# A change to a kernel

A Trainium2 kernel in Tile. Each change is traced through the code before it is run; then its result is given, and at the end why.

## The inputs

From the reference program:

~~~python
D_MODEL = 1024
BATCH = 1
SEQ = 512
DEPTH = 1
HEAD_DIM = 64
RWKV_HEADS = 8
RWKV_WIDTH = RWKV_HEADS * HEAD_DIM
ATT_Q_HEADS = 8
ATT_KV_HEADS = 2
ATT_GROUP = ATT_Q_HEADS // ATT_KV_HEADS
ATT_WIDTH = ATT_Q_HEADS * HEAD_DIM
KV_WIDTH = ATT_KV_HEADS * HEAD_DIM
WINDOW = 128
BLOCK = 128
DECAY_LORA = 32
ICLR_LORA = 32
GATE_LORA = 96
D_FF = 2816
N_BRANCH = 2
RMS_EPS = 1e-6
GN_EPS = 64e-5
RWKV_COLS = 3 * RWKV_WIDTH + DECAY_LORA + ICLR_LORA + GATE_LORA
ATT_COLS = ATT_WIDTH + 2 * KV_WIDTH
GATE_COLS = N_BRANCH * D_MODEL
IN_COLS = RWKV_COLS + ATT_COLS + GATE_COLS
kernel_name = "rwkv7_swa_sink_macaron_hybrid"
_first_inputs = setup_inputs
_narrow_inputs = setup_inputs
~~~

The reference program's inputs, by name, type and shape:

~~~text
x: float32 [1, 512, 1024]
ffn1_norm: float32 [1, 1024]
ffn1_w_gate: float32 [1, 1024, 2816]
ffn1_w_up: float32 [1, 1024, 2816]
ffn1_w_down: float32 [1, 2816, 1024]
mix_norm: float32 [1, 1024]
w_in: float32 [1, 1024, 4512]
rwkv_mu: float32 [1, 1696]
rwkv_w0: float32 [1, 512]
rwkv_w_lora_up: float32 [1, 32, 512]
rwkv_a0: float32 [1, 512]
rwkv_a_lora_up: float32 [1, 32, 512]
rwkv_g_lora_up: float32 [1, 96, 512]
rwkv_k_k: float32 [1, 512]
rwkv_k_a: float32 [1, 512]
rwkv_r_k: float32 [1, 8, 64]
rwkv_ln_w: float32 [1, 512]
rwkv_ln_b: float32 [1, 512]
attn_q_norm: float32 [1, 64]
attn_k_norm: float32 [1, 64]
attn_sinks: float32 [1, 8]
w_branch_rwkv: float32 [1, 512, 1024]
w_branch_attn: float32 [1, 512, 1024]
w_out: float32 [1, 1024, 1024]
ffn2_norm: float32 [1, 1024]
ffn2_w_gate: float32 [1, 1024, 2816]
ffn2_w_up: float32 [1, 1024, 2816]
ffn2_w_down: float32 [1, 2816, 1024]
final_norm: float32 [1, 1024]
~~~

## The kernel

This version passes the check below. Parts that the changes do not touch are left out, as marked.

~~~python
from contextlib import ExitStack, contextmanager
import concourse.bass as bass
import concourse.tile as tile
from concourse import mybir
from concourse._compat import with_exitstack
from concourse.masks import make_identity
F32 = mybir.dt.float32
F32R = mybir.dt.float32r
U8 = mybir.dt.uint8
AF = mybir.ActivationFunctionType
ALU = mybir.AluOpType
AX = mybir.AxisListType
P = 128
T = 512
RW = 512
D = 1024
KT = D // P
DFF = 2816
FT = DFF // P
GROUPS = ((0, 8), (8, 8), (16, 6))
PAIRS = (set(range(2, 22, 2)), set(range(0, 22, 2)))
SUMS = (1, 1, 1, 1)
HT = T // 2
HD = 64
C = 64
NCH = T // C
NB = T // P
DECAY = 0.6065306597126334
RMS_EPS = 1e-6
GN_EPS = 64e-5
NEG = -1.0e30
PITCH = 4 * (16 * C + 16)
TINY = 1.0e-24
COL_R, COL_K, COL_V, COL_L = 0, 512, 1024, 1536
COL_Q, COL_AK, COL_AV, COL_GR, COL_GA = 1696, 2208, 2336, 2464, 3488
WU = 512
WB = {"a": (4, 4, 4), "b": (3, 3, 3)}
JOBS = ("k0 r0 v0 k1 r1 v1 K V q0 k2 r2 v2 q1 k3 r3 v3 q2 q3 "
        + " ".join([f"g{c}" for c in range(16)] + [f"b{c}" for c in range(8)])).split()
RATIO = 0.65
LUMP = 1280.0
XS = (1, 3, 5, 7)
LATE = 6
GEV = 0
AHEAD = 4
LOE = (1,)
WSUM = 1200.0
HOP = 900.0
class InOrder:
    def __init__(self, tc, engine):
        self.tc, self.engine = tc, engine
    def __getattr__(self, name):
        f = getattr(self.engine, name)
        return lambda *a, **k: self.tc.keep_in_program_order(f(*a, **k))
class Counted:
    def __init__(self, pe):
        self.pe, self.clock = pe, 0.0
    def matmul(self, out, lhsT, rhs, **k):
        self.pe.matmul(out, lhsT=lhsT, rhs=rhs, **k)
        self.clock += 4 * max(_free(lhsT) / 2, _free(rhs)) / 2.4
    def transpose(self, out, in_, ident):
        self.pe.transpose(out, in_, ident)
        self.clock += 2 * _free(in_) / 2.4
def interleave(lanes, pe, dense):
    ready = [0.0] * len(lanes)
    live = list(range(len(lanes)))
    credit = 0.0
    while live:
        i = next((i for i in live if ready[i] <= pe.clock), None)
        if i is None:
# ... lines 71 to 73 left out
        before = pe.clock
# ... lines 75 to 79 left out
        ready[i] = pe.clock + wait
        while credit >= LUMP:
            d = next(dense, 0.0)
            credit = credit - d if d else 0.0
def _free(a):
    n = 1
    for d in a.shape[1:]:
        n *= d
    return n
@with_exitstack
def hybrid_layer_kernel(
    ctx: ExitStack,
    tc: tile.TileContext,
    x, ffn1_norm, ffn1_w_gate, ffn1_w_up, ffn1_w_down, mix_norm, w_in,
    rwkv_mu, rwkv_w0, rwkv_w_lora_up, rwkv_a0, rwkv_a_lora_up, rwkv_g_lora_up,
    rwkv_k_k, rwkv_k_a, rwkv_r_k, rwkv_ln_w, rwkv_ln_b,
    attn_q_norm, attn_k_norm, attn_sinks,
    w_branch_rwkv, w_branch_attn, w_out,
    ffn2_norm, ffn2_w_gate, ffn2_w_up, ffn2_w_down, final_norm,
    out,
    dbg=None,
):
    nc = tc.nc
    v, s, g, pe, dma = nc.vector, nc.scalar, nc.gpsimd, nc.tensor, nc.sync
    ALLP = slice(0, P)
    const = ctx.enter_context(tc.tile_pool(name="const", bufs=1))
    big = ctx.enter_context(tc.tile_pool(name="big", bufs=1))
    wpool = ctx.enter_context(tc.tile_pool(name="wpool", bufs=4))
    gp = ctx.enter_context(tc.tile_pool(name="gp", bufs=1))
    dram = ctx.enter_context(tc.tile_pool(name="dram", bufs=1, space=bass.MemoryType.DRAM))
    cur = {}
    ps = ctx.enter_context(tc.tile_pool(name="ps", bufs=4, space=bass.MemoryType.PSUM))
    def debug(name, ap):
        if dbg is not None and name in dbg:
            dma.dma_start(out=dbg[name], in_=ap)
    BUFS = {"g": 10, "w": 10, "t": 4, "hl": 4, "sm": 2, "fs": 2, "pt": 2, "AR": 3, "UV": 2, "GT": 2, "X": 2, "Zq": 2, "GI": 2,
            "bv": 2, "qn": 2, "S": 3, "tb": 2, "gt": 1, "xt": 4, "th": 4, "tl": 4, "rq": 2, "rd": 2, "Z": 2, "YT": 2, "W": 2, "h": 16, "wx": 5, "mg": 16, "o": 2}
    def slot(tag="g", shape=(P, T), dtype=F32, name=None):
        pool = gp if tag in ("g", "t", "hl", "sm", "fs", "gt") else cur["x" if tag in ("xt", "th", "tl") else "p"]
        return pool.tile(list(shape), dtype, tag=tag, name=name or tag, bufs=BUFS.get(tag, 1))
    @contextmanager
    def phase(name, which="p"):
        with tc.tile_pool(name=name, bufs=1) as p_:
            cur[which] = p_
            yield
    def psmm(st="a"):
        return ps.tile([P, T], F32, tag="mm" + st, name="mm", bufs=1)
    def pssm(st="a"):
        return ps.tile([P, T], F32, tag="sm" + st, name="sm", bufs=3)
    def load_raw(src, nk, nc_, st):
        raw = wpool.tile([P, WU], F32, tag="wr" + st, name="wr", bufs=WB[st][0])
        dma.dma_start(out=raw[:, :nk * nc_].rearrange("p (k c) -> p k c", c=nc_), in_=src)
        return raw
    def split_w(raw, nk, nc_, st, e=None):
        n = nk * nc_
        nb = WB[st]
        hi = wpool.tile([P, WU], F32R, tag="wh" + st, name="wh", bufs=nb[1])
        lo = wpool.tile([P, WU], F32R, tag="wl" + st, name="wl", bufs=nb[2])
        s.copy(out=hi[:, :n], in_=raw[:, :n])
        (e or v).tensor_tensor(out=lo[:, :n], in0=raw[:, :n], in1=hi[:, :n].bitcast(F32), op=ALU.subtract)
        return (hi[:, :n].rearrange("p (k c) -> p k c", c=nc_),
                lo[:, :n].rearrange("p (k c) -> p k c", c=nc_))
    def load_cols(w, c0, ncols, k0=0, k1=KT, st="a", raws=None, e=None):
        r = []
        view = None if raws else w.rearrange("(k p) c -> p k c", p=P)
        step = WU // ncols
        for k in range(k0, k1, step):
            n = min(step, k1 - k)
            raw = raws.pop(0) if raws else load_raw(view[:, k:k + n, c0:c0 + ncols], n, ncols, st)
            hi, lo = split_w(raw, n, ncols, st, e)
            r += [(hi[:, i, :], lo[:, i, :]) for i in range(n)]
        return r
    def mm3(acc, lhs, rhs, first=True, last=True):
        n = len(lhs)
        for k in range(n):
            (ah, al), (bh, bl) = lhs[k], rhs[k]
            pe.matmul(acc, lhsT=ah, rhs=bh, start=(first and k == 0), stop=False)
            pe.matmul(acc, lhsT=ah, rhs=bl, start=False, stop=False)
            pe.matmul(acc, lhsT=al, rhs=bh, start=False, stop=(last and k == n - 1))
    def split(src, hi, lo):
        s.copy(out=hi, in_=src)
        v.tensor_tensor(out=lo, in0=src, in1=hi.bitcast(F32), op=ALU.subtract)
    ident = const.tile([P, P], F32, name="ident")
    make_identity(nc, ident)
    ones = const.tile([P, P], F32, name="ones")
    g.memset(ones, 1.0)
    bones_ = slot("t")[:, 0:P]
    g.memset(bones_, 0.0)
    g.memset(bones_[0:HD, 0:HD], 1.0)
    g.memset(bones_[HD:P, HD:P], 1.0)
    bones = const.tile([P, P], F32R, name="bones")
    g.tensor_copy(out=bones, in_=bones_)
    eps_rms = const.tile([P, 1], F32, name="eps_rms")
    g.memset(eps_rms, RMS_EPS)
    ffn1 = phase("ffn1"), phase("ffn1x", "x")
    for p_ in ffn1:
        p_.__enter__()
    xv = x[0].rearrange("(b p) d -> p b d", p=P)
    fn1 = slot("fn1", (P, P))
    dma.dma_start(out=fn1[0:KT, :], in_=ffn1_norm[0].rearrange("(n p) -> n p", p=P))
    xtok = []
    first = {}
    def load_x(j):
        t_ = slot("xt", (P, NB, 2 * P))
        dma.dma_start(out=t_, in_=xv[:, :, j * 2 * P:(j + 1) * 2 * P])
        xtok.append(t_)
    def load_first(which, w, u, st):
        view = w.rearrange("(k p) c -> p k c", p=P)
        first.setdefault(which, []).append(load_raw(view[:, 4 * u:4 * u + 4, 0:P], 4, P, st))
    load_x(0)
    load_first("g", ffn1_w_gate[0], 0, "a")
    load_x(1)
    load_first("u", ffn1_w_up[0], 0, "b")
    load_x(2)
    load_x(3)
    load_first("g", ffn1_w_gate[0], 1, "a")
    load_first("u", ffn1_w_up[0], 1, "b")
    vps = pssm()
    pe.transpose(vps[:, 0:KT], fn1[0:KT, :], ident[0:KT, 0:KT])
    fn1c = const.tile([P, KT], F32, name="fn1c")
    v.tensor_copy(out=fn1c, in_=vps[:, 0:KT])
    xT = [slot("g", name="xT") for k in range(KT)]
    x1d = dram.tile([D, T], F32, name="x1d")
    xh = [big.tile([P, T], F32R, name=f"xh{k}") for k in range(KT)]
    xl = [big.tile([P, T], F32R, name=f"xl{k}") for k in range(KT)]
    xhl = list(zip(xh, xl))
    rs = big.tile([P, T], F32, name="rs")
    def gain_split(k, src, gcol):
        a = s.activation(xh[k], src, AF.Copy, scale=gcol)
        return a, v.scalar_tensor_tensor(out=xl[k], in0=src, scalar=gcol, in1=xh[k].bitcast(F32),
                                         op0=ALU.mult, op1=ALU.subtract)
    ssq_acc = {}
    def ssq_add(k, src, e=None):
        sq = slot("t")
        s.activation(sq, src, AF.Square)
        if k == 0:
            ssq_acc["t"] = sq
        else:
            o = slot("t")
            e = e or (v if k in (1, 3, 5, 7) else g)
            e.tensor_tensor(out=o, in0=ssq_acc["t"], in1=sq, op=ALU.add)
            ssq_acc["t"] = o
    def newton(var, y0, o, tag="t", add=None):
        t_ = slot(tag)
        s.activation(t_, y0, AF.Square)
        if add is None:
            v.tensor_tensor(out=t_, in0=var, in1=t_, op=ALU.mult)
        else:
            v.scalar_tensor_tensor(out=t_, in0=var, scalar=add, in1=t_, op0=ALU.add, op1=ALU.mult)
        v.scalar_tensor_tensor(out=o, in0=t_, scalar=-3.0, in1=y0, op0=ALU.add, op1=ALU.mult)
    def rs_finish():
        p_ = pssm()
        pe.matmul(p_, lhsT=ones, rhs=ssq_acc["t"], start=True, stop=True)
        var = slot("t")
        s.activation(var, p_, AF.Identity, scale=1.0 / D, bias=eps_rms)
        y0 = slot("t")
        s.activation(y0, var, AF.Abs_reciprocal_sqrt)
        m_ = slot("t")
        newton(var, y0, m_)
        v.tensor_scalar(out=rs, in0=m_, scalar1=-0.5, scalar2=None, op0=ALU.mult)
    pe, v, s = (InOrder(tc, e) for e in (nc.tensor, nc.vector, nc.scalar))
    pgu = [pssm("a"), pssm("b")]
    wgu = [[], []]
    def first_split(j):
        wgu[j] += load_cols(None, 0, P, 0, 4, st="ab"[j], raws=first["gu"[j]])
    def first_mm(k):
        for j in (0, 1):
            mm3(pgu[j], wgu[j][k:k + 1], xhl[k:k + 1], first=(k == 0), last=(k + 1 == KT))
    def keep(k, p_):
        if k in XS:
            s.copy(out=xT[k], in_=p_)
        else:
            v.tensor_copy(out=xT[k], in_=p_)
    kept = []
    for k in range(KT):
        p_ = (psmm if k % 4 < 2 else pssm)("ab"[k % 2])
        for b in range(NB):
            pe.transpose(p_[:, b * P:(b + 1) * P], xtok[k // 2][:, b, (k % 2) * P:(k % 2 + 1) * P], ident)
        started = gain_split(k, p_, fn1c[:, k:k + 1])
        if k in (0, 3):
            first_split(0)
# ... lines 261 to 263 left out
        else:
            kept.append((k, p_))
        if k > 1:
            first_mm(k - 2)
        if k == KT - 1:
            nextw = [load_cols(ffn1_w_gate[0], P, P), load_cols(ffn1_w_up[0], P, P, st="b")]
    for k, p_ in kept:
        keep(k, p_)
    for k in (KT - 2, KT - 1):
        first_mm(k)
    pe, v, s = nc.tensor, nc.vector, nc.scalar
    later = ExitStack()
    for i_ in started:
        later.enter_context(tc.issue_after(i_.ins))
    for k in range(KT):
        ssq_add(k, xT[k], v)
    rs_finish()
    cen = const.tile([P, HD], F32, name="cen")
# ... lines 282 to 284 left out
    gmask = const.tile([P, 6, C], F32, name="gmask")
    g.memset(gmask, 1.0)
    for h in (0, 1):
        sl = gmask[h * HD:(h + 1) * HD]
        for a_, op_ in ((0, ALU.is_gt), (1, ALU.is_gt), (2, ALU.is_ge), (3, ALU.is_ge)):
            g.affine_select(out=sl[:, a_, :], in_=sl[:, a_, :], compare_op=op_, fill=0.0,
                            base=0, channel_multiplier=-1, pattern=[[1, C]])
    mcur = const.tile([P, P], F32, name="mcur")
# ... lines 293 to 295 left out
    pprev = const.tile([P, P], U8, name="pprev")
# ... lines 297 to 301 left out
    negs = const.tile([P, 1], F32, name="negs")
    g.memset(negs, NEG)
    smask = const.tile([P, NCH, C], F32, name="smask")
    g.memset(smask, 1.0)
    g.memset(smask[:, :, 0:1], 0.0)
    ctiny = const.tile([P, 1], F32, name="ctiny")
    g.memset(ctiny, -TINY)
    ctiny2 = const.tile([P, 1], F32, name="ctiny2")
    g.memset(ctiny2, TINY)
    eps_gn = const.tile([P, 1], F32, name="eps_gn")
    g.memset(eps_gn, GN_EPS)
    rows = {}
    vin = slot("vin", (P, P))
    g.memset(vin, 0.0)
    pos = 0
    def add_rows(name, ap, n):
        nonlocal pos
        g.dma_start(out=vin[pos:pos + n, 0:ap.shape[-1]], in_=ap)
        rows[name] = pos
        pos += n
    add_rows("mix_norm", mix_norm[0].rearrange("(n p) -> n p", p=P), 8)
    add_rows("ffn2_norm", ffn2_norm[0].rearrange("(n p) -> n p", p=P), 8)
    add_rows("mu", rwkv_mu[0, 0:1664].rearrange("(n p) -> n p", p=P), 13)
    add_rows("mug", rwkv_mu[:, 1600:1696], 1)
    g.dma_start(out=vin[pos:pos + 1, :].rearrange("p (a b c) -> p a b c", a=2, b=2),
                in_=rwkv_mu[:, 1536:1600].rearrange("p (a c) -> p a c", a=2).unsqueeze(2).broadcast_to([1, 2, 2, 32]))
    pos += 1
    for nm, ap in (("w0", rwkv_w0), ("a0", rwkv_a0), ("k_k", rwkv_k_k), ("k_a", rwkv_k_a),
                   ("ln_w", rwkv_ln_w), ("ln_b", rwkv_ln_b)):
        add_rows(nm, ap[0].rearrange("(n p) -> n p", p=P), 4)
    add_rows("r_k", rwkv_r_k[0].rearrange("(n h) d -> n (h d)", h=2), 4)
    for nm, ap in (("qn", attn_q_norm), ("kn", attn_k_norm)):
        g.dma_start(out=vin[pos:pos + 1, 0:HD], in_=ap)
        g.dma_start(out=vin[pos:pos + 1, HD:P], in_=ap)
        rows[nm] = pos
        pos += 1
    NV = pos
    def block_sums(j, x0, x1, g0, g1):
        a_ = slot("xt", (P, 4, HT))
        t_ = slot("xt", (P, 4, HT))
        lo_, hi_ = slice(0, HT), slice(HT, T)
        v.tensor_tensor(out=a_[:, 0, :], in0=x0[:, hi_], in1=x0[:, lo_], op=ALU.subtract)
        v.tensor_tensor(out=a_[:, 1, :], in0=x1[:, hi_], in1=x1[:, lo_], op=ALU.subtract)
        s.activation(a_[:, 2, :], x0[:, hi_], AF.Copy, scale=g0)
        s.activation(t_[:, 0, :], a_[:, 0, :], AF.Copy, scale=g0)
        for i, (b0, b1) in enumerate(((x1[:, hi_], t_[:, 0, :]), (x1[:, hi_], a_[:, 2, :]), (a_[:, 1, :], t_[:, 0, :]))):
            v.scalar_tensor_tensor(out=t_[:, 1 + i, :], in0=b0, scalar=g1, in1=b1, op0=ALU.mult, op1=ALU.subtract)
        h_ = slot("th", (P, 4, HT), F32R)
        l_ = slot("tl", (P, 4, HT), F32R)
        split(t_, h_, l_)
        return h_, l_
    def ffn_pair(ws, f, tb):
        def b_(c):
            if c < 4:
                return [(tb[j][0][:, c, :], tb[j][1][:, c, :]) for j in range(KT // 2)]
            k, t_ = {4: (0, 0), 5: (1, 0), 6: (1, 1)}[c]
            return [tuple(z[2 * j + k][:, t_ * HT:(t_ + 1) * HT] for z in (xh, xl)) for j in range(KT // 2)]
        raw = []
        for st, w in zip("ab", ws):
            w = w.rearrange("(j k p) c -> p j k c", p=P, k=2)
            q = {}
            for m in (0, 1):
                for k in (0, 1):
                    c = slice((f + m) * P, (f + m + 1) * P)
                    if m == 0:
                        q[m, k] = load_raw(w[:, :, k, c], KT // 2, P, st)
                    else:
                        q[m, k] = slot("wx", (P, WU))
                        dma.dma_start(out=q[m, k].rearrange("p (k c) -> p k c", c=P), in_=w[:, :, k, c])
            raw.append(q)
        def tt(e, o, a, b, op=ALU.add):
            e.tensor_tensor(out=o, in0=a, in1=b, op=op)
        def prod(which, c):
            o = pssm("ab"[cnt[0] % 2])
            cnt[0] += 1
            for j in (0, 1):
                mm3(o[:, j * HT:(j + 1) * HT], parts(which(j), j), b_(c))
            return o
        def parts(r, j):
            h_, l_ = split_w(r, KT // 2, P, "ab"[j])
            return [(h_[:, k, :], l_[:, k, :]) for k in range(KT // 2)]
        cnt = [0]
        E = [(v, g)[n] for n in SUMS]
        x0, x1 = (slot("xt", (P, 2, T)) for _ in (0, 1))
        s1 = slot("g", name="s1")
        p_ = prod(lambda j: raw[j][0, 0], 4)
        s.copy(out=s1, in_=p_)
        p_ = prod(lambda j: raw[j][0, 1], 5)
        tt(v, x0[:, 0], s1, p_)
        S = [slot("wx", (P, WU)) for _ in (0, 1)]
        for j in (0, 1):
            tt(E[0], S[j], raw[j][1, 0], raw[j][1, 1])
        p5 = prod(lambda j: S[j], 0)
        for j in (0, 1):
            tt(E[1], S[j], S[j], raw[j][0, 0], ALU.subtract)
        p_ = prod(lambda j: S[j], 1)
        tt(v, s1, s1, p_)
        for j in (0, 1):
            tt(E[2], raw[j][1, 0], raw[j][0, 0], raw[j][1, 0], ALU.subtract)
        p_ = prod(lambda j: raw[j][1, 0], 2)
        tt(v, x1[:, 0], s1, p_)
        tt(v, s1, s1, p5)
        tt(v, x1[:, 1], x1[:, 0], p5)
        p_ = prod(lambda j: raw[j][1, 1], 3)
        tt(v, x1[:, 0], x1[:, 0], p_, ALU.subtract)
        for j in (0, 1):
            tt(E[3], S[j], raw[j][0, 1], S[j], ALU.subtract)
        p_ = prod(lambda j: S[j], 6)
        tt(v, x0[:, 1], s1, p_)
        return x0, x1
    def ffn_h(wg, wu, f0, nf, pairs, tb, ahead=None):
        hh = []
        def act(gate, up):
            sg = slot("t")
            sv = sg if len(gate.shape) == 2 else sg.rearrange("p (a c) -> p a c", a=2)
            v.tensor_tensor(out=sv, in0=gate, in1=rs if len(gate.shape) == 2 else rs.rearrange("p (a c) -> p a c", a=2),
                            op=ALU.mult)
            s.activation(sg, sg, AF.Silu)
            v.tensor_tensor(out=sv, in0=sv, in1=up, op=ALU.mult)
            h_ = slot("h", dtype=F32R)
            l_ = slot("h", dtype=F32R)
            split(sg, h_, l_)
            hh.append((h_, l_))
        for f in range(f0, f0 + nf):
            if f in pairs:
                for x_ in ffn_pair((wg, wu), f, tb):
                    x_ = x_.rearrange("p t (m c) -> p t m c", m=2)
                    act(x_[:, :, 0, :], x_[:, :, 1, :])
                continue
            if f - 1 in pairs:
                continue
            pw = ahead.pop(0) if ahead else None
            if not pw:
                pw = [load_cols(wg, f * P, P), load_cols(wu, f * P, P, st="b")]
            if isinstance(pw[0], list):
                w, pw = pw, [pssm(), pssm("b")]
                for j in (0, 1):
                    mm3(pw[j], w[j], xhl)
            act(*pw)
        return hh
    rsh = slot("rsh")
    v.tensor_scalar(out=rsh, in0=rs, scalar1=0.5, scalar2=None, op0=ALU.mult)
    tb = [block_sums(j, xT[2 * j], xT[2 * j + 1], fn1c[:, 2 * j:2 * j + 1], fn1c[:, 2 * j + 1:2 * j + 2])
          for j in range(KT // 2)]
    for hi_, (f0, nf) in enumerate(GROUPS):
        hh = ffn_h(ffn1_w_gate[0], ffn1_w_up[0], f0, nf, PAIRS[0], tb, [pgu, nextw] if hi_ == 0 else None)
        if hi_ == 0:
            later.close()
            vps = pssm()
            pe.transpose(vps[:, 0:P], vin, ident)
            vec = const.tile([P, NV], F32, name="vec")
            v.tensor_copy(out=vec, in_=vps[:, 0:NV])
            def col(name, i=0):
                return vec[:, rows[name] + i:rows[name] + i + 1]
            mu0 = rows["mu"]
            omu = const.tile([P, 15], F32, name="omu")
            v.tensor_scalar(out=omu, in0=vec[:, mu0:mu0 + 15], scalar1=-1.0, scalar2=1.0, op0=ALU.mult, op1=ALU.add)
            hkk = const.tile([P, 4], F32, name="hkk")
            v.tensor_scalar(out=hkk, in0=vec[:, rows["k_k"]:rows["k_k"] + 4], scalar1=0.5, scalar2=None, op0=ALU.mult)
            omka = const.tile([P, 4], F32, name="omka")
            v.tensor_scalar(out=omka, in0=vec[:, rows["k_a"]:rows["k_a"] + 4], scalar1=-1.0, scalar2=1.0,
                            op0=ALU.mult, op1=ALU.add)
            hlnw = const.tile([P, 4], F32, name="hlnw")
            v.tensor_scalar(out=hlnw, in0=vec[:, rows["ln_w"]:rows["ln_w"] + 4], scalar1=-0.5, scalar2=None, op0=ALU.mult)
            qkg = const.tile([P, 2], F32, name="qkg")
            v.tensor_tensor(out=qkg[:, 0:1], in0=col("qn"), in1=col("kn"), op=ALU.mult)
            v.tensor_scalar(out=qkg[:, 1:2], in0=qkg[:, 0:1], scalar1=-0.5 * HD ** -0.5, scalar2=None, op0=ALU.mult)
            sink = const.tile([P, 8], F32, name="sink")
            g.dma_start(out=sink, in_=attn_sinks.partition_broadcast(P) if len(attn_sinks.shape) == 1
                        else attn_sinks[0].partition_broadcast(P))
        for k in range(KT):
            pd = psmm("ab"[k % 2])
            mm3(pd, load_cols(ffn1_w_down[0], k * P, P, f0, f0 + nf, st="ab"[k % 2]), hh)
            t_ = slot("t")
            v.tensor_tensor(out=t_, in0=pd, in1=rsh, op=ALU.mult)
            v.tensor_tensor(out=xT[k], in0=xT[k], in1=t_, op=ALU.add)
            if hi_ == len(GROUPS) - 1:
                gain_split(k, xT[k], col("mix_norm", k))
                ssq_add(k, xT[k])
                dma.dma_start(out=x1d[k * P:(k + 1) * P, :], in_=xT[k])
                debug(f"x1_{k}", xT[k])
    for p_ in ffn1[::-1]:
        p_.__exit__(None, None, None)
    rs_finish()
    win = w_in[0]
    def evac_shift(p_, mi, o, n=P):
        pt = slot("pt", (P, T + 4))
        g.memset(pt[:, 0:1], 0.0)
        v.tensor_tensor(out=pt[:n, 1:T + 1], in0=p_[:n], in1=rs[:n], op=ALU.mult)
        s.activation(o[:n], pt[:n, 1:T + 1], AF.Copy, scale=omu[:n, mi:mi + 1])
        v.scalar_tensor_tensor(out=o[:n], in0=pt[:n, 0:T], scalar=vec[:n, mu0 + mi:mu0 + mi + 1],
                               in1=o[:n], op0=ALU.mult, op1=ALU.add)
        return o
# ... lines 495 to 511 left out
    lod = dram.tile([3, RW, T], F32, name="lod")
    raw = load_raw(win.rearrange("(k p) c -> p k c", p=P)[:, :, COL_L:COL_L + HD], KT, HD, "a")
    lw = []
    for u in (0, 1):
        hi, lo = (wpool.tile([P, WU], F32R, tag=t_, name=t_, bufs=WB["a"][1]) for t_ in ("wha", "wla"))
        r_, hi, lo = (t_.rearrange("p (k a c) -> p k a c", a=n, c=32) for t_, n in ((raw, 2), (hi, 4), (lo, 4)))
        for a in (0, 1):
            ra = r_[:, 4 * u:4 * u + 4, a, :].unsqueeze(2).broadcast_to([P, 4, 2, 32])
            ha, la_ = (t_[:, :, 2 * a:2 * a + 2, :] for t_ in (hi, lo))
            s.copy(out=ha, in_=ra)
# ... lines 522 to 534 left out
    s.copy(out=la, in_=l0)
    for r_ in (slice(32, 64), slice(96, P)):
        v.tensor_tensor(out=la[r_], in0=l0[r_], in1=la[r_].bitcast(F32), op=ALU.subtract)
    gd = dram.tile([2 * D, T], F32, name="gd")
    COLS = {"k": COL_K, "r": COL_R, "v": COL_V, "q": COL_Q, "K": COL_AK, "V": COL_AV, "g": COL_GR, "b": 0}
    SHIFT = {"k": 4, "r": 0, "v": 8}
    done = {}
    def finish(what, p_):
        c, i = what[0], int(what[1:] or 0)
        if c == "b":
            t_ = slot("g")
            dma.dma_start(out=t_, in_=gd[(KT + i) * P:(KT + i + 1) * P, :])
            s.activation(t_, t_, AF.Sigmoid)
            v.tensor_tensor(out=t_, in0=t_, in1=p_, op=ALU.mult)
            m2s.append(t_)
            return
        if c in SHIFT:
            o = evac_shift(p_, SHIFT[c] + i, slot("g"))
        elif c == "q":
            o = slot("w", name="qn")
            s.copy(out=o, in_=p_)
        elif c == "g" and GEV:
            o = slot("gt")
            s.copy(out=o, in_=p_)
            g.tensor_tensor(out=o, in0=o, in1=rs, op=ALU.mult)
            dma.dma_start(out=gd[i * P:(i + 1) * P, :], in_=o)
        else:
            o = slot("gt" if c == "g" else "w")
            v.tensor_tensor(out=o, in0=p_, in1=rs, op=ALU.mult)
            if c == "g":
# ... lines 565 to 571 left out
    def next_job():
        for n, what in enumerate(jobs):
            c, i = what[0], int(what[1:] or 0)
            if c == "b" and not yas or c in SHIFT and i > begun["p"] + 1 or c == "q" and i > begun["a"] + 1:
                continue
            return jobs.pop(n)
        return None
    def dense_stream():
        ahead = []
        count = 0
        while True:
            while len(ahead) < AHEAD:
                what = next_job()
                if what is None:
                    break
                c, i = what[0], int(what[1:] or 0)
                for u in ((0,) if c == "b" else (0, 1)):
                    ahead.append((what, u, "ab"[count % 2], load_cols(
                        w_branch_attn[0] if c == "b" else win, COLS[c] + i * P, P, 4 * u, 4 * u + 4, st="ab"[count % 2],
                        e=(v, g)[LOE[(2 * count + u) % len(LOE)]])))
                count += 1
            if not ahead:
                if not jobs:
                    return
                yield 0.0
                continue
            what, u, sx, w_ = ahead.pop(0)
            c = what[0]
            if u == 0:
# ... lines 601 to 610 left out
    def load_yas():
        for i in range(4):
            o = slot("t")
            dma.dma_start(out=o, in_=yd_[(4 + i) * P:(5 + i) * P, :])
            h_, l_ = (slot("w", dtype=F32R, name="yas") for _ in (0, 1))
            split(o, h_, l_)
            yas.append((h_, l_))
    jobs = list(JOBS)
    sp = Counted(pe)
    dense = dense_stream()
    def need(*whats):
        while not all(w_ in done for w_ in whats):
            yield 300.0
    for i in range(4):
        cs = slice(i * P, (i + 1) * P)
        for kind in range(3):
# ... lines 627 to 638 left out
            else:
                s.activation(o, pz, AF.Sigmoid, bias=col(("w0", "a0")[kind], i))
            dma.dma_start(out=lod[kind, cs, :], in_=o)
    zero = slot("g")
    g.memset(zero, 0.0)
    gis = [dram.tile([2 * NCH * PITCH], F32, name="gi", bufs=2) for _ in (0, 1)]
    for a in gis:
        a = a[:].rearrange("(p c) -> p c", p=P)
        dma.dma_start(out=a[:, 0:T], in_=zero)
        dma.dma_start(out=a[:, T:], in_=zero[:, 0:a.shape[1] - T])
    def head_sums(x_, sx="a"):
        hi = slot("t", dtype=F32R, name="hi")
        s.copy(out=hi, in_=x_)
        lo = slot("t", dtype=F32R, name="lo")
        v.tensor_tensor(out=lo, in0=x_, in1=hi.bitcast(F32), op=ALU.subtract)
        yield WSUM
        o = pssm(sx)
        pe.matmul(o, lhsT=bones, rhs=hi, start=True, stop=False)
        pe.matmul(o, lhsT=bones, rhs=lo, start=False, stop=True)
        sp.clock += 430.0
        return o
    def lod_load(kind, i):
        o = slot("g")
        dma.dma_start(out=o, in_=lod[kind, i * P:(i + 1) * P, :])
        return o
    yd_ = dram.tile([D, T], F32, name="yd_")
    def prep(i):
        begun["p"] = max(begun["p"], i)
        yield from need(*(c + str(i) for c in "krv"))
        km, rm, vm = (done.pop(c + str(i)) for c in "krv")
        sg = lod_load(0, i)
        av = lod_load(1, i)
        AR = slot("AR", (P, NCH, 2, C))
# ... lines 672 to 685 left out
        s.activation(E3, dc, AF.Exp, scale=DECAY)
        q = slot("hl", (P, NCH), name="qn")
        v.tensor_tensor(out=q[:, 0:NCH - 1], in0=eM[:, 1:NCH], in1=c3(E2)[:, 0:NCH - 1, C - 1], op=ALU.mult)
        yield 500.0
# ... lines 690 to 704 left out
        BK = slot("BK", (P, NCH, 2, C))
        HS = (slice(0, HD), slice(HD, P))
# ... lines 707 to 719 left out
        GT = slot("GT", (P, NCH // 2, 2, 6, C))
# ... lines 721 to 734 left out
        UV = slot("UV", (P, NCH, 2, C))
# ... lines 736 to 741 left out
        bv = slot("bv")
# ... lines 743 to 745 left out
    def blocks(t, b, i, j):
        base = t[:, i * b:(i + 1) * b, j * b:(j + 1) * b]
        ap = [list(q_) for q_ in base.ap]
        return bass.AP(tensor=base.tensor, offset=base.offset, ap=[ap[0], [2 * b * 17, 8 // b], ap[1], ap[2]])
    def bmm(o, a_, b_, pr, n, b, r=None):
        r = r or b
        np_ = o.shape[0]
        pv_ = pr[0:np_, 0:n * r * b * b].rearrange("p (m s c u) -> p m s c u", m=n, s=r, c=b)
        sh = [np_, r, b, b]
        for m in range(n):
            v.tensor_tensor(out=pv_[:, m], in0=a_[:, m].unsqueeze(2).broadcast_to(sh),
                            in1=b_[:, m].rearrange("p u c -> p c u").unsqueeze(1).broadcast_to(sh), op=ALU.mult)
        v.tensor_reduce(out=o, in_=pv_, axis=AX.X, op=ALU.add)
    def solve(i, st):
        GT = st["GT"]
        GI = slot("GI", (P, NCH, C))
        U = slot("U", (HD, 16, 16))
        Y = slot("Y", (HD, 16, 16))
# ... lines 764 to 767 left out
        tm = dram.tile([2 * NCH * PITCH], F32, name="tm", bufs=2)
        yd = dram.tile([HD, 256], F32, name="yd", bufs=2)
        gi = gis[i % 2]
        def mats(a, h):
            return a[h * NCH * PITCH:(h + 1) * NCH * PITCH].rearrange("(n z) -> n z", z=PITCH)[:, 0:C * C].rearrange(
                "n (s c) -> s n c", c=C)
        def diag(a, b, n, off):
            a = a[:].rearrange("(m z) -> m z", z=PITCH * b // C)[0:n]
            ap = [list(q_) for q_ in a.ap]
            return bass.AP(tensor=a.tensor, offset=a.offset + off, ap=[ap[0], [C, 16], [1, 16]])
# ... lines 778 to 786 left out
        for b in (2, 4, 8):
            pr = slot("pr", (P, 512))
            V = slot("V", (HD, 64))[:, 0:8 * b].rearrange("p (m s c) -> p m s c", s=b, c=b)
# ... lines 790 to 801 left out
        W, X = slot("W", (P, 1, 4, 16)), slot("W", (P, 1, 4, 16))
        for o, a_, b_ in ((W, Y0, U1), (X, W, Y1)):
# ... lines 804 to 813 left out
    def wkv(i, sx):
# ... lines 815 to 817 left out
        HS = (slice(0, HD), slice(HD, P))
        OS = (slice(HD, P), slice(0, HD))
        Y1T = slot("YT", (P, 256))
        Y1Tv = Y1T.rearrange("p (n c) -> p n c", c=32)
        v.transpose(Y1Tv[0:32], GI[0:32, :, 0:32])
# ... lines 823 to 825 left out
        for n in range(NCH):
            for h in (0, 1):
                r0 = h * HD
                sp.matmul(p1[r0 + 32:r0 + HD, n * 32:(n + 1) * 32], lhsT=GT[r0:r0 + 32, n // 2, h, n % 2, 32:],
                          rhs=Y1Tv[r0:r0 + 32, n, :], start=True, stop=True)
        P1 = slot("YT", (P, 256))
        for r0 in (32, 96):
            s.copy(out=P1[r0:r0 + 32], in_=p1[r0:r0 + 32, 0:256])
# ... lines 834 to 847 left out
        for n in range(NCH):
# ... lines 849 to 855 left out
            X = slot("X", (P, C))
# ... lines 857 to 889 left out
            yield HOP
        ended.append(i)
        gl = slot("pt", (P, T + 4), name="gl")[:, 0:T]
        dma.dma_start(out=gl, in_=lod[2, i * P:(i + 1) * P, :])
# ... lines 894 to 904 left out
        v.tensor_tensor(out=ysb, in0=ysb, in1=m_, op=ALU.mult)
        v.tensor_scalar(out=ysb, in0=ysb, scalar1=hlnw[:, i:i + 1], scalar2=col("ln_b", i),
                        op0=ALU.mult, op1=ALU.add)
        v.tensor_tensor(out=ysb, in0=ysb, in1=st[i]["bv"], op=ALU.add)
        v.tensor_tensor(out=ysb, in0=ysb, in1=gl, op=ALU.mult)
        debug(f"yr{i}", ysb)
# ... lines 911 to 913 left out
        yield 0.0
    def qk_norm(x_, gcol, o):
        sq = slot("w", name="tb")
        s.activation(sq, x_, AF.Square)
        yield 1000.0
        pss = yield from head_sums(sq, "b")
        yield 500.0
        var = slot("w", name="tb")
        s.activation(var, pss, AF.Identity, scale=1.0 / HD, bias=eps_rms)
        y0 = slot("w", name="tb")
        s.activation(y0, var, AF.Abs_reciprocal_sqrt)
        newton(var, y0, y0, "w")
        v.scalar_tensor_tensor(out=o, in0=x_, scalar=gcol, in1=y0, op0=ALU.mult, op1=ALU.mult)
    def att_kv():
        yield from need("K", "V")
        kn, vT = done.pop("K"), done.pop("V")
        yield from qk_norm(kn, qkg[:, 1:2], kn)
        ks = slot("w", name="ks")
# ... lines 932 to 937 left out
        s.copy(out=vtok, in_=pvt)
        kvs.append(((kn, ks), vtok.rearrange("p (b c) -> p b c", c=P)))
        yield 5000.0
    def att_q(i):
        begun["a"] = i
        yield from need(f"q{i}")
        qr = done.pop(f"q{i}")
        sq = slot("w", name="tb")
        s.activation(sq, qr, AF.Square)
        yield 1000.0
        pq = pssm("b")[:, 0:2 * NB].rearrange("p (b h) -> p b h", h=2)
        for b in range(NB):
            sp.matmul(pq[:, b, :], lhsT=sq[:, b * P:(b + 1) * P], rhs=bones.bitcast(F32)[:, 0:P:HD], start=True, stop=True)
        rq = slot("rq", (P, 4, NB, 2))
        var, y0, t0, o = (rq[:, j] for j in range(4))
        v.tensor_tensor(out=var, in0=pq, in1=rsc[:, 1, :].unsqueeze(2).broadcast_to([P, NB, 2]), op=ALU.mult)
        v.tensor_scalar(out=var, in0=var, scalar1=RMS_EPS, scalar2=None, op0=ALU.add)
# ... lines 955 to 959 left out
        v.tensor_tensor(out=o, in0=o, in1=rsc[:, 0, :].unsqueeze(2).broadcast_to([P, NB, 2]), op=ALU.mult)
        qs_.append((qr, o))
        yield 1500.0
    def att(i):
        yield from att_q(i)
        (qn, rq), (kd, vtv) = qs_[i], kvs[0]
        kv = i // 2
        po = pssm("b")
        for h in (0, 1):
            hq = 2 * i + h
            hs = slice(h * HD, (h + 1) * HD)
            S = slot("w", name="S")
            Sv = S.rearrange("p (b c) -> p b c", c=P)
            for b2 in (0, 1):
                pS = pssm("b")
                pSv = pS.rearrange("p (b a c) -> p b a c", b=2, a=2)
                for bb in (0, 1):
                    b = 2 * b2 + bb
                    qs = qn[hs, b * P:(b + 1) * P]
                    if b == 0:
                        sp.matmul(pSv[:, 0, 1, :], lhsT=qs, rhs=kd[(kv + h) % 2][hs, 0:P], start=True, stop=True)
# ... lines 981 to 990 left out
            v.tensor_reduce(out=mx, in_=Sv, axis=AX.X, op=ALU.max)
            v.tensor_tensor(out=mx, in0=mx, in1=rq[:, :, h], op=ALU.mult)
            v.tensor_scalar(out=nm, in0=mx, scalar1=sink[:, hq:hq + 1], scalar2=-1.0, op0=ALU.max, op1=ALU.mult)
            yield 1500.0
            for b in range(NB):
                s.activation(Sv[:, b, :], Sv[:, b, :], AF.Exp, scale=rq[:, b, h:h + 1], bias=nm[:, b:b + 1],
                             accum_out=dn[:, b:b + 1])
            s.activation(es, nm, AF.Exp, bias=sink[:, hq:hq + 1])
# ... lines 999 to 1026 left out
    def lane_p(j):
        for i in (j, j + 2):
            while i > 1 and st[i - 1] is None:
                yield 300.0
            yield from prep(i)
            yield from solve(i, st[i])
    def lane_w(j):
        for i in (j, j + 2):
            yield from wkv(i, "ab"[j])
    def lane_a():
        yield from att_kv()
        for i in range(4):
            yield from att(i)
        yield 3000.0
        load_yas()
        yield 3000.0
    interleave([lane_w(0), lane_w(1), lane_p(0), lane_p(1), lane_a()], sp, dense)
    for _ in dense:
        pass
    for i in range(4):
        o = ys.get(i)
        if i < 3:
            o = slot("t")
            dma.dma_start(out=o, in_=yd_[i * P:(i + 1) * P, :])
        split(o, xh[i], xl[i])
    mix1.__exit__(None, None, None)
    ffn2x = phase("ffn2x", "x")
    ffn2x.__enter__()
    tb = []
    with phase("mix2"):
        mg = []
        for k in range(KT):
            m1 = slot("g")
            dma.dma_start(out=m1, in_=gd[k * P:(k + 1) * P, :])
            s.activation(m1, m1, AF.Sigmoid)
            sx = "ab"[k % 2]
            pr_ = psmm(sx)
            mm3(pr_, load_cols(w_branch_rwkv[0], k * P, P, 0, 4, st=sx), xhl[0:4])
            v.tensor_tensor(out=m1, in0=m1, in1=pr_, op=ALU.mult)
            v.tensor_tensor(out=m1, in0=m1, in1=m2s[k], op=ALU.add)
            h_ = slot("mg", dtype=F32R)
            l_ = slot("mg", dtype=F32R)
            split(m1, h_, l_)
            mg.append((h_, l_))
        acc = [[slot("g", name="acc") for _ in (0, 1)] for b in range(NB)]
        for k in range(KT):
            p_ = psmm("ab"[k % 2])
            mm3(p_, load_cols(w_out[0], k * P, P, st="ab"[k % 2]), mg)
            xk = slot("g", name="xk")
            dma.dma_start(out=xk, in_=x1d[k * P:(k + 1) * P, :])
            v.tensor_tensor(out=xk, in0=xk, in1=p_, op=ALU.add)
            debug(f"x2_{k}", xk)
            gain_split(k, xk, col("ffn2_norm", k))
            ssq_add(k, xk)
            if k % 2:
                tb.append(block_sums(k // 2, xe, xk, col("ffn2_norm", k - 1), col("ffn2_norm", k)))
            xe = xk
            pt_ = pssm()
            for b in range(NB):
                pe.transpose(pt_[:, b * P:(b + 1) * P], xk[:, b * P:(b + 1) * P], ident)
            for b in range(NB):
                s.copy(out=acc[b][k // 4][:, (k % 4) * P:(k % 4 + 1) * P], in_=pt_[:, b * P:(b + 1) * P])
    rs_finish()
    prc = pssm()
    for b in range(NB):
        pe.transpose(prc[:, b * P:(b + 1) * P], rs[:, b * P:(b + 1) * P], ident)
    rcol = const.tile([P, NB], F32, name="rcol")
    v.tensor_scalar(out=rcol, in0=prc.rearrange("p (b c) -> p b c", c=P)[:, :, 0], scalar1=0.5, scalar2=None,
                    op0=ALU.mult)
    ffn2 = phase("ffn2")
    ffn2.__enter__()
    fnb = slot("fnb", (P, D))
    s.dma_start(out=fnb, in_=final_norm[0].partition_broadcast(P))
    fs = const.tile([P, NB, 8], F32, name="fs")
    ov = out[0].rearrange("(b p) d -> p b d", p=P)
    for hi_, (f0, nf) in enumerate(GROUPS):
        hh = ffn_h(ffn2_w_gate[0], ffn2_w_up[0], f0, nf, PAIRS[1], tb)
        for dh in (0, 1):
            wd = []
            for f in range(nf):
                wd += load_cols(ffn2_w_down[0], dh * 512, 512, f0 + f, f0 + f + 1, st="ab"[f % 2])
            pds = ([psmm(), psmm("b"), pssm(), pssm("b")] if dh == 0
                   else [pssm(), pssm("b"), pssm(), pssm("b")])
            end = hi_ == len(GROUPS) - 1 and dh == 1
            nt = 6 if end else 0
            def down(f, b):
                bs = slice(b * P, (b + 1) * P)
                mm3(pds[b], [(a[:, bs], c[:, bs]) for a, c in hh[f:f + 1]], wd[f:f + 1],
                    first=(f == 0), last=(f + 1 == nf))
            for f in range(nf - nt):
                for b in range(NB):
                    down(f, b)
            for b in range(NB):
                for f in range(nf - nt, nf):
                    down(f, b)
                a_ = acc[b][dh]
                v.scalar_tensor_tensor(out=a_, in0=pds[b], scalar=rcol[:, b:b + 1], in1=a_, op0=ALU.mult, op1=ALU.add)
                if hi_ == len(GROUPS) - 1 and dh == 0:
                    j_ = slot("t")
                    s.activation(j_, a_, AF.Square, scale=1.0 / 32, accum_out=fs[:, b, 0:1])
                    v.tensor_scalar(out=fs[:, b, 1:2], in0=fs[:, b, 0:1], scalar1=RMS_EPS, scalar2=None, op0=ALU.add)
                    v.tensor_tensor(out=a_, in0=a_, in1=fnb[:, 0:512], op=ALU.mult)
                if end:
                    m0, m1, y0, va, t0, t1, r_ = (fs[:, b, j:j + 1] for j in range(1, 8))
                    j_ = slot("t")
                    s.activation(j_, a_, AF.Square, scale=1.0 / 32, accum_out=m1)
                    s.activation(y0, m1, AF.Abs_reciprocal_sqrt, bias=m0)
                    v.tensor_tensor(out=va, in0=m1, in1=m0, op=ALU.add)
                    v.tensor_scalar(out=t0, in0=y0, scalar1=y0, scalar2=va, op0=ALU.mult, op1=ALU.mult)
                    v.tensor_scalar(out=t1, in0=t0, scalar1=-0.5, scalar2=1.5, op0=ALU.mult, op1=ALU.add)
                    v.tensor_tensor(out=r_, in0=t1, in1=y0, op=ALU.mult)
                    s.activation(acc[b][0], acc[b][0], AF.Copy, scale=r_)
                    s.dma_start(out=ov[:, b, 0:512], in_=acc[b][0])
                    v.scalar_tensor_tensor(out=a_, in0=a_, scalar=r_, in1=fnb[:, 512:1024], op0=ALU.mult, op1=ALU.mult)
                    dma.dma_start(out=ov[:, b, 512:1024], in_=a_)
    ffn2.__exit__(None, None, None)
    ffn2x.__exit__(None, None, None)
_INS = ["x", "ffn1_norm", "ffn1_w_gate", "ffn1_w_up", "ffn1_w_down", "mix_norm", "w_in", "rwkv_mu", "rwkv_w0",
        "rwkv_w_lora_up", "rwkv_a0", "rwkv_a_lora_up", "rwkv_g_lora_up", "rwkv_k_k", "rwkv_k_a", "rwkv_r_k",
        "rwkv_ln_w", "rwkv_ln_b", "attn_q_norm", "attn_k_norm", "attn_sinks", "w_branch_rwkv", "w_branch_attn",
        "w_out", "ffn2_norm", "ffn2_w_gate", "ffn2_w_up", "ffn2_w_down", "final_norm"]
_OUTS = [((1, 512, 1024), "float32")]
def kernel(**inputs):
    import numpy as _np
    import concourse.bacc as _bacc
    import concourse.tile as _tile
# ... lines 1153 to 1156 left out
    for name in _INS:
        a = _np.ascontiguousarray(inputs[name])
        arrays[f"in_{name}_dram"] = a
        args.append(nc.dram_tensor(f"in_{name}_dram", a.shape, _mybir.dt.from_np(a.dtype), kind="ExternalInput").ap())
    for i, (shape, dtype) in enumerate(_OUTS):
        dt = _mybir.dt.from_np(_np.dtype(dtype))
        args.append(nc.dram_tensor(f"out_{i}_dram", shape, dt, kind="ExternalOutput").ap())
    with _tile.TileContext(nc) as tc:
        hybrid_layer_kernel(tc, *args)
    r = _run(nc, [arrays], core_ids=[0])
    got = tuple(r.results[0][f"out_{i}_dram"] for i in range(len(_OUTS)))
    return got[0]
~~~

## The check

Each version is built for the chip and then run in the instruction-level simulator with its race detector on. The run must end, and the outputs must be finite and agree with the reference within bounds. A version can fail by a data race, a semaphore race, a deadlock, NaN or inf, wrong values, a read of memory that it has not written, or a refusal by the build. The simulator fills memory that was never written with NaN and refuses most reads of bytes that still belong to an earlier tile. Tile gives a tile its slot at its first write; tiles of one tag take their slots in the order in which the code first writes them, while other ready work may be reordered; a deadlock over slots is found when the kernel is built.

## Change 1, to the kernel above

~~~diff
--- before.py
+++ after.py
@@ -21,6 +21,7 @@
 PAIRS = (set(range(2, 22, 2)), set(range(0, 22, 2)))
 SUMS = (1, 1, 1, 1)
 HT = T // 2
+EARLY = 6
 HD = 64
 C = 64
 NCH = T // C
@@ -113,7 +114,7 @@
         if dbg is not None and name in dbg:
             dma.dma_start(out=dbg[name], in_=ap)
     BUFS = {"g": 10, "w": 10, "t": 4, "hl": 4, "sm": 2, "fs": 2, "pt": 2, "AR": 3, "UV": 2, "GT": 2, "X": 2, "Zq": 2, "GI": 2,
-            "bv": 2, "qn": 2, "S": 3, "tb": 2, "gt": 1, "xt": 4, "th": 4, "tl": 4, "rq": 2, "rd": 2, "Z": 2, "YT": 2, "W": 2, "h": 16, "wx": 5, "mg": 16, "o": 2}
+            "bv": 2, "qn": 2, "S": 3, "tb": 2, "gt": 1, "xt": 4, "th": 4, "tl": 4, "rq": 2, "rd": 2, "Z": 2, "YT": 2, "W": 2, "h": 16, "wx": 6, "mg": 16, "o": 2}
     def slot(tag="g", shape=(P, T), dtype=F32, name=None):
         pool = gp if tag in ("g", "t", "hl", "sm", "fs", "gt") else cur["x" if tag in ("xt", "th", "tl") else "p"]
         return pool.tile(list(shape), dtype, tag=tag, name=name or tag, bufs=BUFS.get(tag, 1))
@@ -175,7 +176,7 @@
     for p_ in ffn1:
         p_.__enter__()
     xv = x[0].rearrange("(b p) d -> p b d", p=P)
-    fn1 = slot("fn1", (P, P))
+    fn1 = slot("t", name="fn1")[:, 0:P]
     dma.dma_start(out=fn1[0:KT, :], in_=ffn1_norm[0].rearrange("(n p) -> n p", p=P))
     xtok = []
     first = {}
@@ -311,7 +312,7 @@
     eps_gn = const.tile([P, 1], F32, name="eps_gn")
     g.memset(eps_gn, GN_EPS)
     rows = {}
-    vin = slot("vin", (P, P))
+    vin = slot("t", name="vin")[:, 0:P]
     g.memset(vin, 0.0)
     pos = 0
     def add_rows(name, ap, n):
@@ -336,7 +337,7 @@
         rows[nm] = pos
         pos += 1
     NV = pos
-    def block_sums(j, x0, x1, g0, g1):
+    def block_sums(x0, x1, g0, g1):
         a_ = slot("xt", (P, 4, HT))
         t_ = slot("xt", (P, 4, HT))
         lo_, hi_ = slice(0, HT), slice(HT, T)
@@ -350,9 +351,12 @@
         l_ = slot("tl", (P, 4, HT), F32R)
         split(t_, h_, l_)
         return h_, l_
-    def ffn_pair(ws, f, tb):
+    tb, late, s1tag = [], [], ["g"]
+    def ffn_pair(ws, f):
         def b_(c):
             if c < 4:
+                while late:
+                    tb.append(block_sums(*late.pop(0)))
                 return [(tb[j][0][:, c, :], tb[j][1][:, c, :]) for j in range(KT // 2)]
             k, t_ = {4: (0, 0), 5: (1, 0), 6: (1, 1)}[c]
             return [tuple(z[2 * j + k][:, t_ * HT:(t_ + 1) * HT] for z in (xh, xl)) for j in range(KT // 2)]
@@ -382,11 +386,11 @@
             return [(h_[:, k, :], l_[:, k, :]) for k in range(KT // 2)]
         cnt = [0]
         E = [(v, g)[n] for n in SUMS]
-        x0, x1 = (slot("xt", (P, 2, T)) for _ in (0, 1))
-        s1 = slot("g", name="s1")
+        s1 = slot(s1tag[0], name="s1")
         p_ = prod(lambda j: raw[j][0, 0], 4)
         s.copy(out=s1, in_=p_)
         p_ = prod(lambda j: raw[j][0, 1], 5)
+        x0 = slot("xt", (P, 2, T))
         tt(v, x0[:, 0], s1, p_)
         S = [slot("wx", (P, WU)) for _ in (0, 1)]
         for j in (0, 1):
@@ -399,6 +403,7 @@
         for j in (0, 1):
             tt(E[2], raw[j][1, 0], raw[j][0, 0], raw[j][1, 0], ALU.subtract)
         p_ = prod(lambda j: raw[j][1, 0], 2)
+        x1 = slot("xt", (P, 2, T))
         tt(v, x1[:, 0], s1, p_)
         tt(v, s1, s1, p5)
         tt(v, x1[:, 1], x1[:, 0], p5)
@@ -409,7 +414,7 @@
         p_ = prod(lambda j: S[j], 6)
         tt(v, x0[:, 1], s1, p_)
         return x0, x1
-    def ffn_h(wg, wu, f0, nf, pairs, tb, ahead=None):
+    def ffn_h(wg, wu, f0, nf, pairs, ahead=None):
         hh = []
         def act(gate, up):
             sg = slot("t")
@@ -424,7 +429,7 @@
             hh.append((h_, l_))
         for f in range(f0, f0 + nf):
             if f in pairs:
-                for x_ in ffn_pair((wg, wu), f, tb):
+                for x_ in ffn_pair((wg, wu), f):
                     x_ = x_.rearrange("p t (m c) -> p t m c", m=2)
                     act(x_[:, :, 0, :], x_[:, :, 1, :])
                 continue
@@ -441,10 +446,9 @@
         return hh
     rsh = slot("rsh")
     v.tensor_scalar(out=rsh, in0=rs, scalar1=0.5, scalar2=None, op0=ALU.mult)
-    tb = [block_sums(j, xT[2 * j], xT[2 * j + 1], fn1c[:, 2 * j:2 * j + 1], fn1c[:, 2 * j + 1:2 * j + 2])
-          for j in range(KT // 2)]
+    late += [(xT[j], xT[j + 1], fn1c[:, j:j + 1], fn1c[:, j + 1:j + 2]) for j in range(0, KT, 2)]
     for hi_, (f0, nf) in enumerate(GROUPS):
-        hh = ffn_h(ffn1_w_gate[0], ffn1_w_up[0], f0, nf, PAIRS[0], tb, [pgu, nextw] if hi_ == 0 else None)
+        hh = ffn_h(ffn1_w_gate[0], ffn1_w_up[0], f0, nf, PAIRS[0], [pgu, nextw] if hi_ == 0 else None)
         if hi_ == 0:
             later.close()
             vps = pssm()
@@ -1052,7 +1056,8 @@
     mix1.__exit__(None, None, None)
     ffn2x = phase("ffn2x", "x")
     ffn2x.__enter__()
-    tb = []
+    tb.clear()
+    s1tag[0] = "s1"
     with phase("mix2"):
         mg = []
         for k in range(KT):
@@ -1079,7 +1084,11 @@
             gain_split(k, xk, col("ffn2_norm", k))
             ssq_add(k, xk)
             if k % 2:
-                tb.append(block_sums(k // 2, xe, xk, col("ffn2_norm", k - 1), col("ffn2_norm", k)))
+                a_ = xe, xk, col("ffn2_norm", k - 1), col("ffn2_norm", k)
+                if k < EARLY:
+                    tb.append(block_sums(*a_))
+                else:
+                    late.append(a_)
             xe = xk
             pt_ = pssm()
             for b in range(NB):
@@ -1095,12 +1104,14 @@
                     op0=ALU.mult)
     ffn2 = phase("ffn2")
     ffn2.__enter__()
-    fnb = slot("fnb", (P, D))
-    s.dma_start(out=fnb, in_=final_norm[0].partition_broadcast(P))
     fs = const.tile([P, NB, 8], F32, name="fs")
     ov = out[0].rearrange("(b p) d -> p b d", p=P)
     for hi_, (f0, nf) in enumerate(GROUPS):
-        hh = ffn_h(ffn2_w_gate[0], ffn2_w_up[0], f0, nf, PAIRS[1], tb)
+        hh = ffn_h(ffn2_w_gate[0], ffn2_w_up[0], f0, nf, PAIRS[1])
+        if hi_ == len(GROUPS) - 1:
+            fnb = [slot("wx", name="fnb") for _ in (0, 1)]
+            for j in (0, 1):
+                s.dma_start(out=fnb[j], in_=final_norm[0, j * 512:(j + 1) * 512].partition_broadcast(P))
         for dh in (0, 1):
             wd = []
             for f in range(nf):
@@ -1125,7 +1136,7 @@
                     j_ = slot("t")
                     s.activation(j_, a_, AF.Square, scale=1.0 / 32, accum_out=fs[:, b, 0:1])
                     v.tensor_scalar(out=fs[:, b, 1:2], in0=fs[:, b, 0:1], scalar1=RMS_EPS, scalar2=None, op0=ALU.add)
-                    v.tensor_tensor(out=a_, in0=a_, in1=fnb[:, 0:512], op=ALU.mult)
+                    v.tensor_tensor(out=a_, in0=a_, in1=fnb[0], op=ALU.mult)
                 if end:
                     m0, m1, y0, va, t0, t1, r_ = (fs[:, b, j:j + 1] for j in range(1, 8))
                     j_ = slot("t")
@@ -1137,7 +1148,7 @@
                     v.tensor_tensor(out=r_, in0=t1, in1=y0, op=ALU.mult)
                     s.activation(acc[b][0], acc[b][0], AF.Copy, scale=r_)
                     s.dma_start(out=ov[:, b, 0:512], in_=acc[b][0])
-                    v.scalar_tensor_tensor(out=a_, in0=a_, scalar=r_, in1=fnb[:, 512:1024], op0=ALU.mult, op1=ALU.mult)
+                    v.scalar_tensor_tensor(out=a_, in0=a_, scalar=r_, in1=fnb[1], op0=ALU.mult, op1=ALU.mult)
                     dma.dma_start(out=ov[:, b, 512:1024], in_=a_)
     ffn2.__exit__(None, None, None)
     ffn2x.__exit__(None, None, None)
~~~

### Trace

1. Hunks in order.
 - `EARLY = 6`: new constant.
 - `"wx": 5` becomes 6 buffers of 2 KiB.
 - `fn1` moves from its own 512-byte tag to columns 0:P of a `t` tile (pool `gp`, 4 slots).
 - `vin` moves likewise.
 - `block_sums` loses `j`; `tb, late, s1tag` become shared lists.
 - `b_` empties `late` on its first call with `c < 4`.
 - `s1` takes the tag in `s1tag[0]`; `x0` and `x1` are created just before their first writes.
 - `ffn_h` and `ffn_pair` lose `tb`.
 - FFN1's block sums are queued in `late`, four of them.
 - Before `mix2`: `tb.clear()`, `s1tag[0] = "s1"`.
 - In `mix2`: k = 1, 3, 5 run at once, k = 7 is deferred.
 - `fnb` becomes two `wx` tiles, loaded after the last group's `ffn_h`; its two reads become `fnb[0]` and `fnb[1]`.

2. Does `fn1` keep its bytes until they are read? It is written by `dma.dma_start(out=fn1[0:KT, :]...)` and read by `pe.transpose(vps[:, 0:KT], fn1[0:KT, :], ...)`. Only rows 0:8, columns 0:128 are read, and all of them are loaded. The only visible earlier `t` user is `bones_`. The next ones are the `ssq_add` tiles, written after the transpose in the code. It closes.

3. Does `vin` starve tag `t`? It is first written by `g.memset(vin, 0.0)`, after `rs_finish()`, and last read by `pe.transpose(vps[:, 0:P], vin, ident)` after group 0. So three slots remain during group 0.
 - `act` creates one `sg` and is done with it at `split(sg, h_, l_)`, so each call holds one tile.
 - `rs_finish` before it needs `var`, `y0`, `t_` and `m_`; `m_` is first written after `var` was last read, and these finish without `vin`.
 - The down loop's `t_` tiles follow the transpose, which waits on no later `t` tile.
 - The second `rs_finish` comes after `vin` is free.
 No cycle appears. The lines between `cen` and `negs` are left out and unchanged; if one takes a `t` tile, it does so before `vin`. The memset covers columns 0:P, which the transpose reads whole.

4. Shape of the `vin` view: `vin[pos:pos + 1, :].rearrange("p (a b c) -> ...", a=2, b=2)` needs 128 columns, giving c = 32. The view has 128 columns, as the old tile had.

5. FFN1, first pair. `PAIRS[0]` starts at 2, so f = 0 uses `pgu` and f = 1 `nextw`. At f = 2: `prod(..., 4)` and `prod(..., 5)` use `xh`/`xl` only, so an empty `tb` is not touched. Then `x0[:, 0]` is written. `prod(lambda j: S[j], 0)` evaluates `b_(0)`, and the `while late` loop appends four entries to `tb` before `tb[j]` for j = 0..3 is indexed. On later calls `late` is empty.

6. Are the `xT` values still the original x? The updates `v.tensor_tensor(out=xT[k], in0=xT[k], in1=t_, ...)` stand in the down loop after group 0's `ffn_h`. f = 2 lies inside group 0, so every deferred read precedes every update in the code, and Tile orders that write after the read. `keep` has filled all eight before. It closes.

7. Tag `xt`, 4 slots, with `x0` live across the block sums. The sequence is x0, a0, t0, a1, t1, a2, t2, a3, t3, x1. Would `t1` need the slot of `x0`? That would be a cycle if slots rotated strictly, as `x0` is read until the pair's `act`. Slots come from a free pool, and the passing code confirms this: eight `xT` tiles stay in tag `g` of 10 slots while every pair takes a new `s1`. With three free slots, t1 needs a0 or t0 released. a0 is done after three `scalar_tensor_tensor` calls and t0 after `split`, neither needing a later `xt` tile. Middle trip (a2, t2) and last (a3, t3) are the same. x1 then finds a slot when one of these ends. The four `xtok` tiles were freed by the transposes before.

8. Tags `th` and `tl`: 4 slots each, one per block sum, four sums. In FFN2, `ffn2x` is a new pool and `tb.clear()` drops the old handles; three early and one late fill 4 slots. Index order is 0, 1, 2, then 3 from k = 7, matching the `(j k p)` layout of the weights. Values in `tb` are right.

9. Tag `g` in FFN2, 10 slots. After k = 4 the eight `acc` tiles are all live. xk4 makes 9, xk5 10; after the k = 5 block sum (5 < 6) and the transposes of xk5 both are released. xk6 and xk7 fill 9 and 10 and now stay live through `late`. Does anything write a `g` tile before they are released? The `s1` of the first pair would, but `s1tag[0] = "s1"` sends it to pool `cur["p"]`, which is `ffn2`. `PAIRS[1]` contains 0, so f = 0 is a pair and empties `late` at its third product. `rs_finish` uses `t`. This closes exactly at ten, without overflow. xk6 and xk7 live in `gp`, not in `mix2`, so the phase exit does not free their bytes.

10. Tag `s1` has one buffer by `BUFS.get(tag, 1)`. Next pair's `s.copy(out=s1, in_=p_)` waits for `tt(v, x0[:, 1], s1, p_)` of the previous pair. That read depends only on earlier products, and the product waiting meanwhile sits in one of three PSUM tiles of its tag. No cycle.

11. `wx` and `fnb`. A pair uses raw[1,*] in four tiles plus two `S`: six. The last pair is f = 20, so `fnb`'s two tiles are written after older ones drain; no later `wx` tile exists. `fnb` holds [128, 512] each, filled by `final_norm[0, j * 512:(j + 1) * 512]`, a 1-D slice as `final_norm[0]` was. Both reads are under the last-group conditions, after the loads; halves 0 and 1 match columns 0:512 and 512:1024. The ACT queue carries them behind waits on earlier work only.

12. Space. The total with FFN pools is near the limit, so the phases are compared in bytes. `ffn1` before: h 32768 + wx 10240 + rsh 2048 + fn1 512 + vin 512 = 46080; after: 32768 + 12288 + 2048 = 47104. `ffn2` before: 32768 + 10240 + fnb 4096 = 47104; after: 32768 + 12288 + s1 2048 = 47104. The x pools are 49152 in both, and the outer pools are the same. The new `ffn1` size equals what `ffn2` already had beside the same pools and at least as many constants. It fits.

13. Scoping: `ffn_pair` only mutates `late` and `tb`; both are bound in the kernel function before any call, and no later rebinding of `tb` remains. All `block_sums` calls pass four arguments. The operands of the two `fnb` reads stay fp32 in SBUF on DVE.

14. Weighing: no fault was found. The riskiest access is the deferred read of xk6/xk7 with tag `g` completely full; `s1tag[0] = "s1"` and the `while late` loop at f = 0 close it. The next is `x0` held across the block sums, closed by allocation from free slots. Small doubt remains over left-out lines that use tag `t`. The forecast is that the version passes.

Verdict before the run: it passes the check (chance of passing: 90 in 100).

### Result

The version passed the check.

## Why change 1 passed

A near version deadlocked:

~~~text
DeadlockException: Deadlock detected!
Tile wr_9896 (needed by I-9897, InstDMACopy from kernel.py::132) is waiting for a slot of tag 'wra' of pool 'wpool' (bufs=4); all of that tag's slots are held by wr_9328, wr_9330, wr_9612, wr_9614.
Tile wr_9622 (needed by I-9623, InstDMACopy from kernel.py::132) is waiting for a slot of tag 'wrb' of pool 'wpool' (bufs=3); all of that tag's slots are held by wr_9336, wr_9338, wr_9620.
Tile wh_9279 (needed by I-9281, InstTensorCopy from kernel.py::139) is waiting for a slot of tag 'wha' of pool 'wpool' (bufs=4); all of that tag's slots are held by wh_9122, wh_9170, wh_9206, wh_9243.
[cut]
~~~

From that version to this one:

~~~diff
--- before.py
+++ after.py
@@ -352,5 +352,5 @@
         split(t_, h_, l_)
         return h_, l_
-    tb, late = [], []
+    tb, late, s1tag = [], [], ["g"]
     def ffn_pair(ws, f):
         def b_(c):
@@ -387,5 +387,5 @@
         cnt = [0]
         E = [(v, g)[n] for n in SUMS]
-        s1 = slot("g", name="s1")
+        s1 = slot(s1tag[0], name="s1")
         p_ = prod(lambda j: raw[j][0, 0], 4)
         s.copy(out=s1, in_=p_)
@@ -1058,4 +1058,5 @@
     ffn2x.__enter__()
     tb.clear()
+    s1tag[0] = "s1"
     with phase("mix2"):
         mg = []
~~~

The tightest place is tag `g` in `gp`, with 10 slots, when the second FFN starts. The eight `acc` tiles stay live until the end. With `EARLY = 6`, the tiles `xk` of k = 6 and k = 7 wait in `late` for their block sum, so all ten slots are held.

At f = 0, `ffn_pair` writes `s1` at its first product, while the `while late` loop runs only at the third. If `s1` came from `g`, its first write would need a slot that only the later block sum frees. `s1tag[0] = "s1"` takes it from a one-buffer tag of the `ffn2` pool instead. In the first FFN `g` holds eight `xT` tiles, so `s1` still fits there.

The near version has `s1 = slot("g", name="s1")` and deadlocks when built. The printed part of its message names `wra`, `wrb` and `wha`, not `g`. Those are weight tiles, likely stuck behind products that cannot proceed while `s1` has no slot. The lines that differ do nothing but move `s1`, which ties the deadlock to that tag.

The deciding rule comes from the code's counts and the stated slot rule: a tile takes its slot at its first write, and same-tag first writes keep code order.

On a chip. No chip run of this version is shown, and a pass in the simulator leaves that open.

The trace in hindsight. The forecast was right. Step 9 decided it: 8 `acc` tiles plus two deferred `xk` tiles make exactly 10, and `s1` goes elsewhere. Steps 7 and 10 close two other slot waits, `x0` held across four block sums and the single `s1` buffer. Recounted, the pool sums of step 12 stand: 46080 to 47104 bytes, and 47104 in both versions. Step 3 left open whether omitted lines take a `t` tile, and the pass settles that for the build. Step 12 gave no full total, and the successful build settles the fit.

To carry over. When a change defers the last reader of some tiles, count the live tiles of their tag and check that no tile of that tag is first written between the deferral and that reader, unless a slot is free or that reader is ready without that write and may be reordered ahead of it.
